# A change to a kernel

A Trainium2 kernel in raw Bass. Each change is traced through the code before it is run; then its result is given, and at the end why.

## The inputs

From the reference program:

~~~python
D_MODEL = 1024
BATCH = 1
SEQ = 512
DEPTH = 1
HEAD_DIM = 64
BLOCK = 128
RMS_EPS = 1e-6
SUBLN_EPS = 1e-5
A_HEADS = 4
A_QK = A_HEADS * 2 * HEAD_DIM
A_WIDTH = A_HEADS * 2 * HEAD_DIM
B_HEADS = 8
B_KV_HEADS = 2
B_GROUP = B_HEADS // B_KV_HEADS
B_WIDTH = B_HEADS * HEAD_DIM
B_KV = B_KV_HEADS * HEAD_DIM
WINDOW = 128
C_HEADS = 8
C_WIDTH = C_HEADS * HEAD_DIM
N_BRANCH = 3
SPLITS = (A_QK, A_QK, A_WIDTH, A_WIDTH,
          B_WIDTH, B_KV, B_KV, B_WIDTH,
          C_WIDTH, C_WIDTH, C_WIDTH, C_HEADS, C_WIDTH,
          N_BRANCH * D_MODEL)
D_IN = sum(SPLITS)
D_MIX = D_MODEL
RG_WIDTH = 3 * D_MIX // 8
HG_WIDTH = 3 * D_MIX // 8
SC_WIDTH = D_MIX - RG_WIDTH - HG_WIDTH
RG_HEADS = RG_WIDTH // HEAD_DIM
HG_HEADS = HG_WIDTH // HEAD_DIM
RG_CONV = 4
SC_CONV = 3
FFN_CONV = 3
RG_C = 8.0
HG_CHUNK = 64
D_FF = 2816
PLE_DIM = 256
EPS = 1e-6
N_PROJ = sum(PROJ_SIZES)
PROJ_SPLITS = [int(s) for s in np.cumsum(PROJ_SIZES)[:-1]]
_drawn_inputs = setup_inputs
def setup_inputs(seed=0):
    out = dict(first_inputs(seed))
    for name, value in second_inputs(seed + 1).items():
        if name != "x":
            out[name + "_2"] = value
    return out
def setup_inputs(seed=0):
    import zlib
    import numpy as np
    out = dict(_drawn_inputs(seed))
    spreads = {}
    factors = {'b_forget': 4.293,
     'lambda_k1': 5.141,
     'lambda_q2': 5.392,
     'subln_gain': 3.149,
     'sinks': 5.693,
     'rg_b_r_2': 23.66,
     'rg_b_i_2': 8.0,
     'mix_out_gain_2': 4.162,
     'norm_ffn_gain_2': 4.993,
     'final_norm_gain_2': 8.078}
    for name, (base, spread) in spreads.items():
        noise = np.random.default_rng([zlib.crc32(name.encode()), seed]).standard_normal(out[name].shape)
        drawn = base * np.exp(spread * noise) if base else spread * noise
        out[name] = __import__('jax').numpy.asarray(drawn.astype(out[name].dtype))
    for name, factor in factors.items():
        out[name] = (out[name] * factor).astype(out[name].dtype)
    return out
~~~

## The kernel

This version passes the check below. Parts that the changes do not touch are left out, as marked.

~~~python
import math
from contextlib import ExitStack
import numpy as np
import concourse.bass as bass
from concourse import mybir
F32 = mybir.dt.float32
F32R = mybir.dt.float32r
U8 = mybir.dt.uint8
ALU = mybir.AluOpType
ACT = mybir.ActivationFunctionType
P = 128
T = 512
H = T // 2
KD = 8
BLK = 4
# ... lines 16 to 24 left out
NR, NS, LOOK = 5, 6, 5
# ... lines 26 to 45 left out
    at = 0
# ... lines 47 to 58 left out
        mat, (one, two) = "win", (gm_col(*x) for x in PAIRS[p])
    elif p < NUP:
        mat, one, two = "ffn_up", P * UPS[p - NGATE], 2816 + P * UPS[p - NGATE]
    else:
        mat, one, two = "ffn_dn", 2 * P * (p - NUP), 2 * P * (p - NUP) + P
# ... lines 64 to 141 left out
class Plan:
    def __init__(self):
        self.steps = []
        self.loads = plan_units()
        self.offset = np.concatenate([[0], np.cumsum([sum(b[3] for b in u) for u in self.loads])])
# ... lines 147 to 164 left out
        self.bank, self.before, self.holder, self.turn = {}, {}, {}, {}
# ... lines 166 to 199 left out
        self.before[tile] = self.holder.get(bank)
# ... lines 201 to 203 left out
    def split_to(self, last):
        while self.split_next <= min(last, len(self.units) - 1):
            factor = self.units[self.split_next][1]
            if factor and factor[1] == "S2" and NGATE <= factor[0] < NUP:
                self.take_any(("sx", factor[0]))
                self.take_any(("sz", factor[0]))
            self.add("split", self.split_next)
            self.split_next += 1
    def enter(self, mat, k, col):
        u, _, begins, _ = self.where[mat, k, col]
        if begins:
            self.split_to(u + LOOK)
# ... lines 216 to 282 left out
    def pair(self, p):
# ... lines 284 to 286 left out
        for x in FACTORS:
            if not (NGATE <= p < NUP and x == "S2"):
                self.split_to(self.unit_of[p, x] + LOOK)
            self.add("product7", p, x)
            if NGATE <= p < NUP and x == "S2":
                j = UPS[p - NGATE] - 1
                self.split_to(self.unit_of[p, x] + NS)
# ... lines 294 to 306 left out
            self.slots += 1
            for n, u in enumerate(us):
                self.slot_of[u] = slot, n * wd
            self.slot_before[us[0]] = self.slot_user.get(slot)
            self.slot_user[slot] = us[-1]
            self.take("S", ("turn", *us[0]))
            self.add("turn", *us)
    def stages(self):
        add, take = self.add, self.take
# ... lines 316 to 321 stand in the diff
            add("square", k)
        for m in range(4):
            take("main", ("kC", m))
        for k in range(KD):
            self.enter("win", k, KC)
            add("kC", k)
        take("S", ("norm1",))
        add("norm1")
        for m in range(4):
            add("kC_out", m)
        self.tile("S", ("qC", 0))
# ... lines 333 to 336 left out
        self.tile("S", ("qC", 1))
# ... lines 338 to 343 left out
        for k in range(KD):
            self.enter("win", k, VC)
            add("vC", k)
            add("x_norm", k)
# ... lines 348 to 351 left out
        def sums(i):
# ... lines 353 to 355 left out
            if i in (3, 5):
                add("parts", "kC" if i == 3 else "qC", 0)
# ... lines 358 to 361 left out
        def parts(i, order):
            if i in order:
                add("parts", *order[i])
        self.tile("last2", ("qC", 3), between=lambda i: parts(i, {1: ("kC", 1), 4: ("qC", 1)}))
# ... lines 366 to 370 left out
        for name in ("kA", "qA"):
            for t in range(4):
                self.tile("first2", (name, t), between=self.slot if (name, t) != ("kA", 0) else lambda i: parts(
# ... lines 374 to 396 left out
        def gate(name, y, t):
# ... lines 398 to 400 left out
            add("gate_out", name, t)
# ... lines 402 to 407 left out
        add("masks_in")
# ... lines 409 to 411 left out
        for t in range(4):
# ... lines 413 to 417 left out
            if t == 2:
                add("t_parts", 0, 0)
        for t in range(4):
            gate("gateB", "yB", t)
            if t == 0:
                add("t_parts", 0, 1)
# ... lines 424 to 429 left out
        add("t_parts", 0, 2)
        for i, (d, n) in enumerate(TURN):
# ... lines 432 to 444 left out
            if i == 3:
                add("t_parts", 0, 3)
# ... lines 447 to 460 left out
    def second(self, add, take):
# ... lines 462 to 469 left out
        add("begin2")
# ... lines 471 to 576 left out
        for j in range(NPAIR):
# ... lines 578 to 581 left out
            for half in range(2):
# ... lines 583 to 588 left out
                if half and j + 1 in UPS:
                    self.split_to(self.unit_of[NGATE + UPS.index(j + 1), "S4"])
# ... lines 591 to 603 left out
                elif j in sums_of:
                    add("t_parts", 3, sums_of[j])
# ... lines 606 to 751 left out
    def up(self, name, *points, by=1):
        self.count[name] = self.count.get(name, 0) + by
        for p in points:
            self.made[p] = (name, self.count[name])
        return self.handles.get(name), by
    def at(self, *point):
        if self.points is None:
            return None, 1
        name, value = self.points.get(point, (None, 1))
        return self.handles.get(name), value
    def last(self, name):
        return self.handles.get(name), self.count[name]
class Engine:
    def __init__(self, do):
        self.do, self.passed = do, {}
    def wait_ge(self, handle, value):
        if handle is not None and self.passed.get(handle.name, 0) < value:
            self.passed[handle.name] = value
            self.do.wait_ge(handle, value)
# ... lines 771 to 776 left out
def build(nc, wall, xT, pT, vec, cst, cu8, rgw, out):
    plan = Plan()
    where, units, bank, before = plan.where, plan.units, plan.bank, plan.before
# ... lines 780 to 799 left out
    loads = plan.loads
# ... lines 801 to 803 left out
    with ExitStack() as ctx:
        base = 16512
        place = {}
        def tensor_at(name, shape, dt, off):
            return nc.alloc_sbuf_tensor_at(name, shape, dt, offset=off)
# ... lines 809 to 822 left out
        raw = [ar(f"raw{i}", BLK * P + 8) for i in range(NR)]
        whi = [ar(f"whi{i}", BLK * P + 8, F32R) for i in range(NS)]
        wlo = [ar(f"wlo{i}", BLK * P + 8, F32R) for i in range(NS)]
# ... lines 826 to 838 left out
        eps6, eps5, one = SM[:, 0:1], SM[:, 1:2], SM[:, 2:3]
# ... lines 840 to 955 left out
        PL = tensor_at("PL", [P, 2 * T], F32R, ffn_work + 16 * T)
# ... lines 957 to 976 left out
            return x.rearrange("p (b two) -> p b two", two=2)
        def far_buffer(h, p, s):
            return (p + s) % 4 if h == 128 else (2 * p + s) % 4
        def totals_at(h, p, i):
            o = TOTALS[h] + T // h * p + i
            return totals[:, o:o + 1]
        names = ["landed_gain", "landed_vec", "landed_cst", "landed_masks", "landed_sums", "landed_decay", "landed_rgw", "landed_p",
                 *(f"landed_raw{i}" for i in range(NR)), *(f"landed_x{i}" for i in range(KD)),
                 *(f"landed_xr{i}" for i in range(2)),
# ... lines 986 to 992 stand in the diff
        def up(name, *points):
            return book.up(name, *points)
        def landing(name, *points):
            return book.up(name, *points, by=16)
        def at(*point):
            return book.at(*point)
        def last(name):
            return book.last(name)
        def follow(table):
            for name, *i in plan.steps:
                if name in table:
                    table[name](*i)
        def tensor(pe):
# ... lines 1006 to 1014 left out
            def proj(tile, mat, col, k, start, stop, ends):
                if tile[0] == "up":
# ... lines 1017 to 1022 left out
                hi, lo, b = whi[u % NS][:, o:o + P], wlo[u % NS][:, o:o + P], ps(*tile)
                if start:
                    free(tile)
                pe.wait_ge(*at("whi", u))
# ... lines 1027 to 1035 left out
            def begin():
# ... lines 1037 to 1039 left out
            def product7(p, x):
                u = plan.unit_of[p, x]
                hi, lo = whi[u % NS], wlo[u % NS]
# ... lines 1043 to 1072 left out
                pe.wait_ge(*at("whi", u))
# ... lines 1074 to 1092 left out
            def kc_tiles(k):
# ... lines 1094 to 1103 left out
                pe.wait_ge(*at("whi", u))
                pe.wait_ge(*at("m_hi", k))
                term(whi, mh, k == 0, False)
                pe.wait_ge(*at("m_lo", k))
                term(whi, ml, False, False)
                pe.wait_ge(*at("wlo", u))
                term(wlo, mh, False, k == KD - 1).then_inc(*up("proj", ("used", u), *[("full", ("kC", 3))] * (k == KD - 1)))
            def first_sums():
                free(("norm1",))
                pe.wait_ge(*at("sq_sum"))
                pe.wait_ge(*at("cst"))
                pe.do.matmul(ps("norm1"), ones, acc, start=True, stop=True).then_inc(*up("summed", ("full", ("norm1",))))
# ... lines 1116 to 1122 left out
            def vc_tiles(k):
                u = where["win", k, VC][0]
                hi, lo = whi[u % NS], wlo[u % NS]
                for m in range(4):
# ... lines 1127 to 1130 left out
                    pe.wait_ge(*at("whi", u))
# ... lines 1132 to 1140 left out
            def token_tiles(name, col, nb, k, his, los):
                u = where["win2" if name == "bv" else "win", k, col][0]
                hi, lo = whi[u % NS][:, 0:nb * P], wlo[u % NS][:, 0:nb * P]
                for m in range(4):
# ... lines 1145 to 1148 left out
                    pe.wait_ge(*at("whi", u))
# ... lines 1150 to 1202 left out
            def turn(*units):
                tile = ("turn", *units[0])
                free(tile)
                for u in units:
                    p = Pr[soft[(*u, 0)] % 6]
                    o = plan.slot_of[u][1]
# ... lines 1209 to 1212 left out
            def values(kind, h, i):
# ... lines 1214 to 1220 left out
                for j in range(n):
                    for kd, hd, _ in us:
                        slot, at_col = plan.slot_of[kd, hd, i]
# ... lines 1224 to 1351 left out
            def half_tile(half, d):
# ... lines 1353 to 1355 left out
                for k in range(KD):
                    u, o, _, _ = where["ple_g", k, P * d]
                    hi, lo = whi[u % NS][:, o:o + P], wlo[u % NS][:, o:o + P]
                    pe.wait_ge(*at("whi", u))
# ... lines 1360 to 1381 left out
            follow({"begin": begin, "product7": product7, "proj": proj, "kC": kc_tiles, "norm1": first_sums,
# ... lines 1383 to 1391 left out
        def scalar(a):
            def tables(name):
                a.do.preload_act_table_set(name)
            def begin():
                a.do.dma_start(VECS[:, 0:KD], vec[:, 0:KD]).then_inc(*landing("landed_gain", ("gain",)))
                tables(LNEXP)
            def free_bank(tile):
                if before[tile] is not None:
# ... lines 1400 to 1405 stand in the diff
                    a.wait_ge(*at("raw", load))
                elif factor[1] == "S2" and kind(factor[0]) == "up":
                    p = factor[0]
                    for tile, y in ((("sx", p), "A21"), (("sz", p), "A11")):
                        m = plan.load_of[p, y]
                        a.wait_ge(*at("raw", m))
                        free_bank(tile)
                        a.do.activation(ps(*tile), raw[m % NR][:, 0:T], ACT.Copy).then_inc(
# ... lines 1414 to 1421 left out
                a.do.activation(whi[u % NS][:, 0:n], x, ACT.Copy).then_inc(*up("whi", ("whi", u)))
# ... lines 1423 to 1443 left out
            def t_parts(g, kp):
# ... lines 1445 to 1488 left out
            def norm1():
                tables(LNEXP)
                a.wait_ge(*at("full", ("norm1",)))
                a.wait_ge(*at("set"))
                rsqrt(rst, ps("norm1"), eps6, 1.0 / 1024, ("empty", ("norm1",))).then_inc(*up("a_norm", ("rst",)))
            def x_norm(k):
# ... lines 1495 to 1515 left out
            def parts(name, t):
# ... lines 1517 to 1547 left out
            def turn(*units):
# ... lines 1549 to 1551 left out
                if plan.slot_before[units[0]]:
                    a.wait_ge(*at("values", plan.slot_before[units[0]]))
                a.do.activation(PTr[plan.slot_of[units[0]][0]][:, 0:wd], ps(*tile)[:, 0:wd], ACT.Copy).then_inc(
# ... lines 1555 to 1570 left out
            def gate_out(name, t):
# ... lines 1572 to 1581 left out
            def gm_out(d, j):
                a.wait_ge(*at("full", ("gm", d, j)))
                a.wait_ge(*at("masks_in"))
# ... lines 1585 to 1835 left out
            follow({"begin": begin, "split": split, "t_sums": t_sums, "t_parts": t_parts, "product7": product7, "first": first, "square": square,
                    "lambda": lam_exp, "norm1": norm1, "x_norm": x_norm,
                    "vC_out": vc_out, "sums": sums, "decay": decay, "parts": parts, "out": out_tile, "vA_out": va_out, "scores": scores, "turn": turn,
                    "vB": vb_out, "values": values, "late": late, "gate_out": gate_out, "gm_out": gm_out,
# ... lines 1840 to 1848 left out
        def vector(v):
            def mul(dst, x, y, *points, name="v_out"):
                v.do.tensor_tensor(dst, x, y, ALU.mult).then_inc(*up(name, *points))
            def add(dst, x, y, *points, name="v_out"):
                v.do.tensor_tensor(dst, x, y, ALU.add).then_inc(*up(name, *points))
            def affine(dst, x, s1, s2, op0, op1, *points, name="v_small"):
# ... lines 1855 to 1858 left out
            def fused(dst, x, s, y, op0, op1, *points, name="v_out"):
                v.do.scalar_tensor_tensor(out=dst, in0=x, scalar=s, in1=y, op0=op0, op1=op1).then_inc(
                    *up(name, *points))
            def begin():
                v.do.memset(HH[:, 0:T].bitcast(F32), 1.0).then_inc(*up("v_set", ("warm",)))
                v.do.memset(AK[:, :].bitcast(F32), 0.0).then_inc(*up("v_set", ("decay_zeros",)))
                for x, value in ((eps6, 1e-6), (eps5, 1e-5), (one, 1.0)):
                    v.do.memset(x, value).then_inc(*up("v_set", ("set",)))
            def first(k):
                v.wait_ge(*at("gain"))
                v.wait_ge(*at("x", k))
                v.wait_ge(*at("m_hi", k))
                fused(ml[k], xk[k], vecs("norm_gain", k), mh[k].bitcast(F32), ALU.mult, ALU.subtract, ("m_lo", k),
                      name="v_lo")
            def square(k):
                if k:
                    v.wait_ge(*at("sq", k))
                    if k > 1:
# ... lines 1877 to 1882 stand in the diff
                sums = sums_at(p)
                arrived = {y: raw[plan.load_of[p, y] % NR][:, 0:T] for y in ("A11", "A12", "A21", "A22")}
                def weights(name, one, two, op):
                    v.do.tensor_tensor(sums[name], one, two, op).then_inc(*up("v_s7", ("s7", p, name)))
                def buffer_free(name):
                    if sum_before[p, name]:
                        v.wait_ge(*at("wlo", plan.unit_of[sum_before[p, name]]))
                if kind(p) == "up":
                    w, bx, bz = plan.unit_of[p, "S2"], ps("sx", p), ps("sz", p)
                    if x == "S2":
                        v.wait_ge(*at("raw", plan.load_of[p, "A22"]))
# ... lines 1894 to 1899 left out
                    elif x == "S3":
# ... lines 1901 to 1903 left out
                        v.wait_ge(*at("whi", w))
                        v.wait_ge(*at("s7", p, "S2"))
                        v.do.tensor_tensor(wlo[w % NS][:, 0:T], bz, whi[w % NS][:, 0:T].bitcast(F32),
                                           ALU.subtract).then_inc(*up("v_lo", ("wlo", w)))
                    elif x == "S4":
                        v.wait_ge(*at("raw", plan.load_of[p, "A12"]))
# ... lines 1910 to 1914 left out
                if x == "S2":
                    for y in ("A22", "A21"):
                        v.wait_ge(*at("raw", plan.load_of[p, y]))
                    buffer_free("S1")
                    weights("S1", arrived["A21"], arrived["A22"], ALU.add)
                    v.wait_ge(*at("raw", plan.load_of[p, "A11"]))
# ... lines 1921 to 1926 left out
                elif x == "A12":
                    w = plan.unit_of[p, "S3"]
                    v.wait_ge(*at("whi", w))
                    v.do.tensor_tensor(wlo[w % NS][:, 0:T], sums["S3"], whi[w % NS][:, 0:T].bitcast(F32),
                                       ALU.subtract).then_inc(*up("v_lo", ("wlo", w)))
                elif x == "S4":
                    v.wait_ge(*at("raw", plan.load_of[p, "A12"]))
                    v.wait_ge(*at("wlo", plan.unit_of[p, "S1"]))
# ... lines 1935 to 2056 left out
            def lam_dots():
                lv = VEC["lam_vec"][0]
                v.wait_ge(*at("vec"))
                for j in range(2):
                    v.do.tensor_tensor_reduce(
                        THr[0][:, 64 * j:64 * j + 64], VECS[:, lv + 128 * j:lv + 128 * j + 64],
                        VECS[:, lv + 128 * j + 64:lv + 128 * j + 128], 1.0, 0.0, ALU.mult, ALU.add,
                        SM[:, 10 + j:11 + j]).then_inc(*up("v_small", ("lam_dot", j)))
                v.wait_ge(*at("lam_exp"))
                v.do.tensor_tensor(SM[:, 14:15], SM[:, 12:13], SM[:, 13:14], ALU.subtract).then_inc(*up("v_small"))
                v.wait_ge(*last("v_small"))
# ... lines 2068 to 2070 left out
            def norm1():
                v.wait_ge(*at("rst"))
                affine(rst8, rst, 0.125, None, ALU.mult, None, ("rst8",), name="v_norm")
# ... lines 2074 to 2076 left out
            def columns1():
                v.wait_ge(*at("full", ("columns1",)))
                v.do.tensor_copy(rcol, ps("columns1")[:, 0:4]).then_inc(
                    *up("v_small", ("rcol",), ("empty", ("columns1",))))
            def out_tile(name, t):
# ... lines 2082 to 2085 left out
                elif name in ("qB", "kB"):
                    v.wait_ge(*at("head_hi", name, t))
                    fused(head_l[name, t], ps(name, t), 0.125 if name == "qB" else 1.0, head_h[name, t].bitcast(F32),
                          ALU.mult, ALU.subtract, ("head_lo", name, t), ("empty", (name, t)), name="v_lo")
            def x_norm(k):
# ... lines 2091 to 2094 left out
                fused(sqs[k % 2], xk[k], vecs("norm_gain", k), rst, ALU.mult, ALU.mult, ("x_normed", k), name="v_norm")
                for n in {2: (1,), 4: (3,), 6: (5,), 7: (7,)}.get(k, ()):
                    v.wait_ge(*at("x_hi", n))
                    v.do.tensor_tensor(hl[n], sqs[n % 2], hh[n].bitcast(F32), ALU.subtract).then_inc(
                        *up("v_lo", ("x_lo", n)))
            def forget_copies():
                for m in range(4):
                    v.wait_ge(*at("full", ("vC", m)))
                    v.do.tensor_copy(CQ[:, 8 * m:8 * m + 8], ps("vF", m)[:, 256:264]).then_inc(
                        *up("v_small", ("fc", m)))
            def sums():
                fx, fn, fa = (GMs[i][0:8, :] for i in range(3))
                v.wait_ge(*at("full", ("sums",)))
                mul(fx, ps("sums")[0:8, :], rst[0:8, :], ("empty", ("sums",)), name="v_small")
                v.wait_ge(*last("v_small"))
                affine(fx, fx, VECS[0:8, VEC["b_forget"][0]:VEC["b_forget"][0] + 1], None, ALU.add, None)
                v.wait_ge(*last("v_small"))
                affine(fn, fx, 0.0, None, ALU.min, None)
                v.wait_ge(*last("v_small"))
                fused(fa, fn, -2.0, fx, ALU.mult, ALU.add, ("forget_abs",), name="v_small")
                v.wait_ge(*at("forget_ln"))
                v.do.tensor_tensor(fn, fn, fa, ALU.subtract).then_inc(*up("v_small"))
                v.wait_ge(*last("v_small"))
                v.do.tensor_tensor_scan(cT[0:8, :], ones[0:8, 0:1].to_broadcast([8, T]), fn, 0.0, ALU.mult,
                                        ALU.add).then_inc(*up("v_small", ("c",)))
            def decay():
                v.wait_ge(*at("cum_hi"))
                v.wait_ge(*at("c"))
                for x, sign in enumerate((1.0, -1.0)):
                    c = slice(T * x, T * x + T)
                    fused(cum_l[:, c], cT[0:8, :], sign, cum_h[:, c].bitcast(F32), ALU.mult, ALU.subtract,
                          ("cum_lo",), name="v_lo")
            def pre(kind, h, i):
                if kind != "C" and i == 0:
                    n = bias_of[kind, h, i]
                    if kind == "A":
                        affine(Br[n % 2], DA, 2.0 ** (-2 * (h + 1)), None, ALU.mult, None, ("bias", n), name="v_soft")
                    else:
                        affine(Br[n % 2][:, 0:256], DB, 2.0 ** -(h + 1), None, ALU.mult, None, ("bias", n),
                               name="v_soft")
            def scores(kind, h, i):
# ... lines 2136 to 2142 left out
                for m in range(2 if kind == "A" else 1):
# ... lines 2144 to 2148 left out
                    v.do.tensor_tensor_reduce(Pr[s % 6][:, 0:wd], ps("scores", *u, m)[:, 0:wd], bias, -1.0, -LOWEST,
                                              ALU.add, ALU.min, stat(u, 0 if kind == "B" else 4 * m + 1)).then_inc(
                        *up("v_soft", ("empty", ("scores", *u, m)), *[most] * (kind != "B")))
                    if kind == "B":
                        v.wait_ge(*last("v_soft"))
                        v.do.tensor_tensor(stat(u, 1), stat(u, 0), no_sink[:, h:h + 1], ALU.min).then_inc(
                            *up("v_soft", most))
            def normal(kind, h, i):
# ... lines 2157 to 2159 left out
                if kind == "A":
                    p1 = Pr[soft[(*u, 1)] % 6][:, 0:wd]
                    v.wait_ge(*at("exp", u, 0))
                    v.do.reciprocal(stat(u, 3), stat(u, 2)).then_inc(*up("v_soft"))
                    v.wait_ge(*at("exp", u, 1))
                    v.do.reciprocal(stat(u, 7), stat(u, 6)).then_inc(*up("v_soft"))
                    v.wait_ge(*last("v_soft"))
                    v.wait_ge(*at("lam"))
                    affine(p1, p1, stat(u, 7), lam, ALU.mult, ALU.mult, name="v_soft")
                    v.wait_ge(*last("v_soft"))
# ... lines 2170 to 2173 left out
                if kind == "B":
                    v.wait_ge(*at("exp_sink", u))
                    add(stat(u, 5), stat(u, 2), stat(u, 4), name="v_soft")
                    v.wait_ge(*last("v_soft"))
                    total = stat(u, 5)
                v.do.reciprocal(stat(u, 3), total).then_inc(*up("v_soft"))
                v.wait_ge(*last("v_soft"))
# ... lines 2181 to 2192 left out
            def gate_out(name, t):
# ... lines 2194 to 2196 left out
                v.wait_ge(*last("v_gate"))
                v.wait_ge(*at("y" + n, t))
                fused(th, th, 0.5, yout[n][t], ALU.mult, ALU.mult, ("gated", name, t), name="v_gate")
            def rg_const():
                sl, nn, la = SM[:, 24:27], SM[:, 27:30], vecs("rg_lam", 0, 3)
                affine(nn, la, 0.0, None, ALU.min, None)
                v.wait_ge(*last("v_small"))
# ... lines 2204 to 2208 left out
                v.do.tensor_tensor(sl, sl, nn, ALU.subtract).then_inc(*up("v_small"))
                v.wait_ge(*last("v_small"))
                affine(SM[:, 30:33], sl, 4.0, None, ALU.mult, None)
                v.wait_ge(*last("v_small"))
# ... lines 2213 to 2215 left out
                v.do.reciprocal(tot, lb).then_inc(*up("v_small"))
                v.wait_ge(*last("v_small"))
                mul(lb, lb, tot, name="v_small")
                v.wait_ge(*last("v_small"))
                v.do.tensor_tensor(lbv, lb, lb, ALU.subtract).then_inc(*up("v_small"))
                v.wait_ge(*last("v_small"))
                affine(olbh, lbv, -0.5, 0.5, ALU.mult, ALU.add, ("lb",))
            def up_out(n, d):
# ... lines 2224 to 2227 left out
                fused(g, g, 1.0, ps("up", n, d), ALU.add, ALU.mult, ("empty", ("up", n, d)), name="v_up")
                if n != "c":
                    v.wait_ge(*last("v_up"))
# ... lines 2231 to 2237 left out
            def wo_out(d):
# ... lines 2239 to 2241 left out
                v.wait_ge(*last("v_out"))
# ... lines 2243 to 2252 left out
            def begin2():
                for z in ZP:
                    v.wait_ge(*at("full", ("wo", 7)))
                    v.do.memset(z[:, 0:16], 0.0).then_inc(*up("v_set", ("zp",)))
            def norms2():
                v.wait_ge(*at("r1"))
                mul(r3, r1, r1, name="v_norm")
                v.wait_ge(*last("v_norm"))
# ... lines 2261 to 2272 left out
            def columns2():
                v.wait_ge(*at("full", ("columns2",)))
                v.do.tensor_copy(rcol2, ps("columns2")[:, 0:4]).then_inc(
                    *up("v_small", ("rcol2",), ("empty", ("columns2",))))
            def bq_out(t):
                v.wait_ge(*at("full", ("bq", t)))
                mul(third(gs, t), ps("bq", t), r3, ("bq", t), ("empty", ("bq", t)), name="v_hg")
            def decays():
                f, k, kd = (blocks(x[:, :], 1) for x in (F3, k3, kd3))
                v.wait_ge(*at("k", 2))
                mul(totals[:, 0:768].rearrange("p (b r) -> p b r", r=1), f[:, :, 0, :], f[:, :, 1, :], name="v_hg")
                mul(kd[:, :, 0, :], k[:, :, 0, :], f[:, :, 1, :], name="v_hg")
                v.wait_ge(*last("v_hg"))
                v.wait_ge(*at("kd_copied"))
                kd = blocks(kd3[:, :], 2)[:, :, 0, :]
                mul(kd, kd, spread_pairs(2, 1, 2), ("kd", 4), name="v_hg")
                for h in (2, 4, 8, 16, 32, 64):
                    o = TOTALS[2 * h]
                    x = pairs_of(h)
                    v.wait_ge(*last("v_hg"))
                    mul(totals[:, o:o + 3 * T // (2 * h)], x[:, :, 0], x[:, :, 1], ("totals", 2 * h), name="v_hg")
            def query(t):
                f, q, qd = (blocks(third(x, t), 1) for x in (F3, q3, qd3))
                v.wait_ge(*at("q_tanh", t))
                fused(third(q3, t), third(q3, t), 1.0, third(gs, t), ALU.add, ALU.mult, ("q", t), name="v_hg")
                v.wait_ge(*last("v_hg"))
                fused(qd[:, :, 0, :], q[:, :, 0, :], 0.0625, f[:, :, 0, :], ALU.mult, ALU.mult, name="v_hg")
                fused(qd[:, :, 1, :], q[:, :, 1, :], 0.0625,
                      totals[:, 256 * t:256 * t + 256].rearrange("p (b r) -> p b r", r=1), ALU.mult, ALU.mult,
                      name="v_hg")
                v.wait_ge(*last("v_hg"))
                qd = blocks(third(qd3, t), 2)[:, :, 1, :]
                mul(qd, qd, spread_pairs(2, 0, 2, t), ("qd", 4, t), name="v_hg")
# ... lines 2306 to 2308 left out
            def log_sums():
                x = logs[:, :].rearrange("p (b r) -> p b r", r=8)
                v.wait_ge(*at("logf"))
                for dst, i, j in ((0, 2, 3), (5, 4, 5), (2, 0, 1), (6, 5, 6), (7, 6, 7)):
                    if dst in (2, 6, 7):
                        v.wait_ge(*last("v_hg"))
                    add(x[:, :, dst], x[:, :, i], x[:, :, j], ("log_sums",), name="v_hg")
            def base_near(part):
                x = logs[:, :].rearrange("p (b r) -> p b r", r=8)
                if part == 0:
# ... lines 2319 to 2321 left out
                    mul(kb, kk, blocks(logs[:, :], 4)[:, :, 1, :], ("base_k_near",), name="v_hg")
                qb, q = (y[:, :].rearrange("p (b r) -> p b r", r=8) for y in (base_q, q3))
                for t, i in ((0, 2),) if part == 0 else ((1, 0), (2, 3)):
                    fused(qb[:, :, t], q[:, :, t], 0.0625, x[:, :, i], ALU.mult, ALU.mult, ("base_q_near",), name="v_hg")
            def level(h, p):
# ... lines 2327 to 2331 left out
                if h == 128:
                    mul(x[:, 384:512], x[:, 384:512], totals_at(h, p, 2).to_broadcast([P, P]), ("qd", 256, p),
                        name="v_hg")
                    return
                x = blocks(x, h)[:, :, 1, :]
                mul(x, x, spread_pairs(h, 0, h, p), ("qd", 2 * h, p), name="v_hg")
            def merge(h):
# ... lines 2339 to 2341 left out
                v.wait_ge(*at("masks_in"))
# ... lines 2343 to 2361 left out
            def conv(z, dst, cw, taps, start, bias=None):
                lead = 16 - (taps - 1)
                if bias is None:
                    affine(dst, z[:, 16:16 + T], VECS[:, cw + taps - 1:cw + taps], None, ALU.mult, None, name="v_conv")
                else:
                    affine(dst, z[:, 16:16 + T], VECS[:, cw + taps - 1:cw + taps], bias, ALU.mult, ALU.add,
                           name="v_conv")
                for j in range(taps - 1):
                    v.wait_ge(*last("v_conv"))
                    fused(dst, z[:, lead + j:lead + j + T], VECS[:, cw + j:cw + j + 1], dst, ALU.mult, ALU.add,
                          *[start] * (j == taps - 2), name="v_conv")
            def au_out(t):
# ... lines 2374 to 2376 left out
                mul(z[:, 16:16 + T], ps("au", t), r3, ("empty", ("au", t)), name="v_conv")
                v.wait_ge(*last("v_conv"))
                conv(z, third(U3, t), VEC["rg_cw"][0] + 4 * t, 4, ("au", t), vecs("rg_cb", t))
            def rg_decay(t):
                b, u, g = third(B3, t), third(U3, t), third(G3, t)
                v.wait_ge(*at("rg_tanh", t, 1))
                fused(b, b, 1.0, u, ALU.add, ALU.mult, ("rg_in", t), name="v_gate")
                v.wait_ge(*at("rg_a2", t))
                fused(g, u, 1.0, g, ALU.add, ALU.mult, ("rg_beta", t), name="v_gate")
            def rg_scan(t):
                b = third(B3, t)
                v.wait_ge(*at("rg_root"))
                mul(b, b, third(G3, t), name="v_gate")
                v.wait_ge(*last("v_gate"))
                v.do.tensor_tensor_scan(third(U3, t), third(A3, t), b, 0.0, ALU.mult, ALU.add).then_inc(
                    *up("v_gate", ("rg", t)))
            def cc_out(t):
                v.wait_ge(*at("full", ("cc", t)))
                v.wait_ge(*at("r6"))
                mul(scc[t], ps("cc", t), r6, ("cc", t), ("empty", ("cc", t)), name="v_conv")
            def cv_out(t):
# ... lines 2398 to 2400 left out
                mul(z[:, 16:16 + T], ps("cv", t), scc[t], ("empty", ("cv", t)), name="v_conv")
                v.wait_ge(*last("v_conv"))
                conv(z, scy[t], VEC["sc_cw"][0] + 3 * t, 3, ("cv", t))
            def bg_out(t):
# ... lines 2405 to 2407 left out
                mul(x, ps("bg", t), r3, ("bg", t), ("empty", ("bg", t)), name="v_gate")
                v.wait_ge(*at("bg_tanh", t))
                fused(g, g, 1.0, x, ALU.add, ALU.mult, ("gs", t), name="v_gate")
# ... lines 2411 to 2413 left out
            def ag_out(t):
# ... lines 2415 to 2417 left out
                mul(g, ps("ag", t), r3, ("ag", t), ("empty", ("ag", t)), name="v_gate")
                v.wait_ge(*at("ag_square", t))
                fused(x, x, 1.0 / 0.044715, g, ALU.add, ALU.mult, ("ag_cube", t), name="v_gate")
                v.wait_ge(*at("ag_tanh", t))
                fused(g, x, 1.0, g, ALU.add, ALU.mult, name="v_gate")
                v.wait_ge(*last("v_gate"))
                fused(u, u, 0.5, g, ALU.mult, ALU.mult, ("rg_y", t), name="v_gate")
            def cb_out(t):
                v.wait_ge(*at("full", ("cb", t)))
                v.wait_ge(*at("cv_scaled", t))
                mul(scy[t], ps("cb", t), scy[t], ("cb", t), ("empty", ("cb", t)), name="v_conv")
# ... lines 2429 to 2432 left out
            def head_out(k):
                src = third(U3, k) if k < 3 else third(k3, k - 3) if k < 6 else scy[k - 6]
                dst, sq = src, third(G3, k) if k < 3 else None if k < 6 else scc[k - 6]
                if 3 <= k < 6:
                    v.wait_ge(*at("mix_hi", k))
                    v.do.tensor_tensor(mixl[k], dst, mixh[k].bitcast(F32), ALU.subtract).then_inc(
                        *up("v_lo", ("mix_lo", k)))
# ... lines 2440 to 2442 left out
            def wout_out(d):
# ... lines 2444 to 2446 left out
                v.wait_ge(*last("v_out"))
                v.wait_ge(*at("h3_hi", d))
                fused(hl[d], xk[d], vecs("ffn_norm", d), hh[d].bitcast(F32), ALU.mult, ALU.subtract, ("h3_lo", d),
                      name="v_lo")
                if 0 < d < KD - 1:
                    v.wait_ge(*at("sq3", d))
                    add(acc3, acc3, sq3[(d - 1) % 2], ("sum3_step", d), ("sum3",), name="v_sq")
# ... lines 2454 to 2457 left out
            def scaled(half, j):
# ... lines 2459 to 2464 left out
                mul(b, b, rff, ("scaled", half, j), name="v_conv")
            def taps(half, j):
                b, o, w = ps("ffn", half, j), cv[(3 * j + 2 * half) % 6], VEC["ffn_cw"][0] + 3 * (NPAIR * half + j)
                v.wait_ge(*at("tap", half, j))
                for i in (1, 0):
                    d = 2 - i
                    fused(o[:, d:T], b[:, 0:T - d], VECS[:, w + i:w + i + 1], o[:, d:T], ALU.mult, ALU.add,
                          *[("conv", half, j)] * (i == 0), *[("empty", ("ffn", 1, j))] * (half and i == 0),
                          name="v_conv")
                    v.wait_ge(*last("v_conv"))
            def swish(j):
                b = ps("ffn", 0, j)
                v.wait_ge(*at("ffn_tanh", j))
                fused(b, b, 1.0, cv[3 * j % 6], ALU.add, ALU.mult, ("swish", j), name="v_gate")
            def product(j):
# ... lines 2480 to 2483 left out
                fused(o, o, 0.5, ps("ffn", 0, j), ALU.mult, ALU.mult, ("product", j), ("empty", ("ffn", 0, j)),
                      name="v_gate")
            def p_in():
                v.wait_ge(*at("p"))
                v.wait_ge(*at("p_hi", 0))
                v.do.tensor_tensor(PL[:, :], PR[:, :], PH[:, :].bitcast(F32), ALU.subtract).then_inc(
                    *up("v_lo", ("p_lo", 0), ("p_lo", 1)))
# ... lines 2491 to 2494 left out
            def embed(d, half):
# ... lines 2496 to 2498 left out
                if (d, half) == (7, 1):
                    v.wait_ge(*at("pg_gate"))
                    mul(y, y, PP[7][:, c], name="v_gate")
                    v.wait_ge(*last("v_gate"))
                    add(xk[7][:, c], y, xk[7][:, c], ("embedded", 7, 1), name="v_gate")
# ... lines 2504 to 2506 left out
                fused(y, y, 1.0, PP[d][:, c], ALU.add, ALU.mult, name="v_gate")
                v.wait_ge(*last("v_gate"))
                v.wait_ge(*at("h4_lo", d))
                fused(xk[d][:, c], y, 0.5, xk[d][:, c], ALU.mult, ALU.add, ("embedded", d, half), name="v_gate")
                if 0 < d < 6:
                    v.wait_ge(*at("sq4", d))
                    add(acc4, acc4, sq4[(d - 1) % 2], ("sum4_step", d), ("sum4",), name="v_sq")
            def last_square(d):
                if d == 7:
                    v.wait_ge(*at("embedded", 7, 1))
                    mul(sq4[1][:, H:T], xk[7][:, H:T], xk[7][:, H:T], ("sq67", 7, 1), name="v_sq")
            def half_out(half):
                c, r = slice(H * half, H * half + H), ps("norm4", half)[:, 0:H]
                v.wait_ge(*at("rs4_bank", half))
                for d in range(KD):
                    if (d, half) == (3, 0):
                        v.wait_ge(*at("full", ("pg", 7, 1)))
                        affine(t4[9 % 4][:, 0:H], ps("pg", 7, 1)[:, 0:H], -44.0, None, ALU.max, None, ("pg_bounded",),
                               ("empty", ("pg", 7, 1)), name="v_gate")
# ... lines 2526 to 2530 left out
            follow({"begin": begin, "split": split, "t_sums": t_sums, "product7": product7, "first": first, "square": square,
                    "lambda": lam_dots, "norm1": norm1, "kC_out": kc_out,
                    "columns1": columns1, "out": out_tile, "x_norm": x_norm, "fc": forget_copies, "sums": sums,
                    "decay": decay, "pre": pre, "scores": scores, "normal": normal, "values": values,
                    "late": late, "gate_out": gate_out, "rg_const": rg_const, "up_out": up_out, "merged": merged,
                    "x_again": x_again, "wo_out": wo_out, "begin2": begin2, "norms2": norms2, "bf_out": bf_out,
# ... lines 2537 to 2542 left out
        def pool(g):
            def lower(lo, x, hi, name, point):
                g.do.tensor_tensor(lo, x, hi.bitcast(F32), ALU.subtract).then_inc(*up(name, point))
            def split(u):
                load, factor = units[u]
                if load is not None:
                    n = int(plan.offset[load + 1] - plan.offset[load])
                    x = raw[load % NR][:, 0:n]
                    g.wait_ge(*at("raw", load))
# ... lines 2552 to 2554 left out
                    n, x = T, sums_at(factor[0])[factor[1]]
                    g.wait_ge(*at("s7", *factor))
                g.wait_ge(*at("whi", u))
                lower(wlo[u % NS][:, 0:n], x, whi[u % NS][:, 0:n], "wlo", ("wlo", u))
            def t_parts(i, kp):
                g.wait_ge(*at("t_hi", i, kp))
                for half in range(2):
                    lo, x, hi = (y[kp][:, T * half:T * half + T] for y in
                                 {0: (TL7, TS7, TH7), 1: (TL8, TS8, TH8), 3: (TLU, TSU, THU)}[i])
# ... lines 2564 to 2569 stand in the diff
                    g.do.memset(AK[r:r + 2, :].bitcast(F32), 1.0).then_inc(*up("g_set", ("decay_ones",)))
                g.wait_ge(*last("g_set"))
            def parts(name, t):
                g.wait_ge(*at("head_hi", name, t))
                lower(head_l[name, t], (kC if name == "kC" else qC)[t], head_h[name, t], "g_lo", ("head_lo", name, t))
            def x_norm(k):
                if k % 2:
                    return
                g.wait_ge(*at("x_hi", k))
                lower(hl[k], sqs[k % 2], hh[k], "g_lo", ("x_lo", k))
            def gate_out(name, t):
                n, th = name[-1], THr[thread[name, t] % 3]
                g.wait_ge(*at("y_hi" + n, t))
                lower(ylo[n, t], th, yhi[n, t], "g_lo", ("y_lo" + n, t))
            def masks_in():
                g.wait_ge(*at("masks"))
                g.do.tensor_copy(CU8[:, :], MF[:, :]).then_inc(*up("g_set", ("masks_in",)))
            def norms2():
                g.wait_ge(*at("r3"))
                g.do.tensor_tensor(r6, r3, r3, ALU.mult).then_inc(*up("g_set", ("r6",)))
            def begin2():
                g.wait_ge(*at("full", ("wo", 7)))
                g.do.memset(ST[:, :], 0.0).then_inc(*up("g_set", ("st_zero",)))
                for x, value in ((up_log, BALANCE), (down_log, -BALANCE), (half_log, -1)):
                    g.do.memset(x, value * math.log(2.0)).then_inc(*up("g_set", ("mid_set",)))
# ... lines 2595 to 2622 left out
                g.wait_ge(*at("f_hi", j))
                lower(FL[j], cv[(3 * j + 2) % 6], FH[j], "g_lo", ("f_lo", j))
            def h4(d):
                g.wait_ge(*at("h4_hi", d))
                lower(hl[d], xk[d], hh[d], "g_lo", ("h4_lo", d))
            def half_out(half):
                c = slice(H * half, H * half + H)
                g.wait_ge(*at("rs4", half))
                for d in LAST_POOL[half]:
# ... lines 2632 to 2638 stand in the diff
            freed = {}
            for u, (n, factor) in enumerate(units):
                if n is not None:
                    freed[n] = [("wlo", u)]
                if factor and factor[1] == "A12":
                    p = factor[0]
                    freed[plan.load_of[p, "A21"]] = [("s_copied", p, "A21") if kind(p) == "up" else ("s7", p, "S3")]
                    freed[plan.load_of[p, "A11"]].append(("s7", p, "S3"))
                    freed[plan.load_of[p, "A22"]].append(("s7", p, "S1"))
                    freed[n].append(("s7", p, "S4"))
            issued = [0]
            def load_to(last):
                while issued[0] <= min(last, len(loads) - 1):
                    n = issued[0]
                    issued[0] += 1
                    w = int(plan.offset[n + 1] - plan.offset[n])
# ... lines 2655 to 2657 left out
                    s.do.dma_start(raw[n % NR][:, 0:w], wall[:, int(plan.offset[n]):int(plan.offset[n + 1])]).then_inc(
                        *landing(f"landed_raw{n % NR}", ("raw", n)))
            def begin():
# ... lines 2661 to 2688 left out
            def begin2():
# ... lines 2690 to 2707 left out
            follow({"split": lambda u: load_to(plan.last_load[u] + NR), "begin": begin, "decay": decay, "masks": masks,
                    "x_again": x_again, "begin2": begin2, "p_in": p_in, "half_out": half_out, "end": end})
# ... lines 2710 to 2797 left out
~~~

## The check

Each version is built for the chip and then run in the instruction-level simulator with its race detector on. The run must end, and the outputs must be finite and agree with the reference within bounds. A version can fail by a data race, a semaphore race, a deadlock, NaN or inf, wrong values, a read of memory that it has not written, or a refusal by the build. The simulator fills memory that was never written with NaN and refuses most reads of bytes that still belong to an earlier tile.

## Change 1, to the kernel above

~~~diff
--- before.py
+++ after.py
@@ -316,6 +316,8 @@
         self.ready = set()
         add("begin")
         for k in range(KD):
+            if k <= LOOK and k == 0:
+                self.split_to(k)
             add("first", k)
             if k <= LOOK:
                 self.split_to(k)
@@ -986,7 +988,7 @@
                  *(f"stored{i}" for i in range(2)),
                  "proj", "product", "small", "scored", "turned", "valued", "hgrn", "summed",
                  "whi", "xhi", "a_out", "a_exp", "a_turn", "a_norm", "a_gate", "a_small", "a_hg",
-                 "v_set", "v_lo", "v_sq", "v_norm", "v_out", "v_small", "v_soft", "v_gate", "v_up", "v_conv", "v_hg",
+                 "v_set", "v_hi", "v_lo", "v_sq", "v_norm", "v_out", "v_small", "v_soft", "v_gate", "v_up", "v_conv", "v_hg",
                  "v_merge", "v_mix", "v_t7", "v_s7", "v_c7", "a_tap", "a_t7", "g_t7", "a_c7", "wlo", "g_lo", "g_set", "g_hg", "g_res"]
         handles = {n: ctx.enter_context(nc.semaphore(n)) for n in names}
         book = Ledger({}, None)
@@ -1400,6 +1402,8 @@
                     a.wait_ge(*at("empty", before[tile]))
             def split(u):
                 load, factor = units[u]
+                if u == 0:
+                    return
                 if load is not None:
                     n = int(plan.offset[load + 1] - plan.offset[load])
                     x = raw[load % NR][:, 0:n]
@@ -1877,6 +1881,10 @@
                         v.wait_ge(*last("v_sq"))
                     add(acc, acc, sqs[(k - 1) % 2], ("sq_step", k), *[("sq_sum",)] * (k == KD - 1), name="v_sq")
             def split(u):
+                if u == 0:
+                    n = int(plan.offset[1])
+                    v.wait_ge(*at("raw", 0))
+                    v.do.tensor_copy(whi[0][:, 0:n], raw[0][:, 0:n]).then_inc(*up("v_hi", ("whi", 0)))
                 if units[u][1] is None:
                     return
                 p, x = units[u][1]
@@ -2564,6 +2572,7 @@
                     lower(lo, x, hi, "g_t7", ("t_lo", i, kp))
             def begin():
                 g.do.memset(AQ[:, :].bitcast(F32), 1.0).then_inc(*up("g_set", ("decay_ones",)))
+            def norm1():
                 g.wait_ge(*at("decay_zeros"))
                 for r in (0, 64):
                     g.wait_ge(*last("g_set"))
@@ -2632,7 +2641,7 @@
                     g.wait_ge(*at("x_final", d))
                     g.do.tensor_tensor(PP[d][:, c], PP[d][:, c], rs4[:, c], ALU.mult).then_inc(
                         *up("g_res", ("final", d, half)))
-            follow({"begin": begin, "split": split, "t_parts": t_parts, "parts": parts, "x_norm": x_norm, "gate_out": gate_out, "masks_in": masks_in, "begin2": begin2,
+            follow({"begin": begin, "split": split, "norm1": norm1, "t_parts": t_parts, "parts": parts, "x_norm": x_norm, "gate_out": gate_out, "masks_in": masks_in, "begin2": begin2,
                     "norms2": norms2, "level": level, "cv_out": cv_out, "residual": residual,
                     "head_out": head_out, "product": product, "h4": h4, "half_out": half_out})
         def sync(s):
~~~

### Trace

1. The hunks, in order.
- Hunk 1 (`stages`): for `k == 0`, `self.split_to(0)` runs before `add("first", 0)`. Touches the step order and `split_next`.
- Hunk 2: a new semaphore name, `v_hi`.
- Hunk 3 (scalar `split`): returns at once for `u == 0`. Removes the wait on `("raw", load)`, the `activation` into `whi[0]` and one increment of `whi`.
- Hunk 4 (vector `split`): for `u == 0`, waits on `("raw", 0)`, copies `raw[0][:, 0:n]` into `whi[0][:, 0:n]`, increments `v_hi` under the point `("whi", 0)`.
- Hunks 5 and 6 (pool): `begin` keeps the `AQ` memset. The wait on `decay_zeros`, the two `AK` memsets and the closing wait become `norm1`, entered in the `follow` table.

2. Step order. Is `("split", 0)` added twice? `split_to` loops `while self.split_next <= min(last, ...)` and does `self.split_next += 1`. The new call adds `("split", 0)` and leaves `split_next` at 1; the old call at k=0 finds 1 <= 0 false. The list becomes begin, split 0, first 0, square 0, first 1, split 1, square 1. At k=5 split 5 is added as before; k=6 and k=7 exceed `LOOK`. Only split 0 and first 0 swap places.

3. Ledger. `up` stores `self.made[p] = (name, self.count[name])` and `at` looks up by point. `("whi", 0)` now resolves to `v_hi` at value 1, and `("whi", u)` for u >= 1 drops by one on `whi`, consistently for producers and waiters. `v_hi` has a single increment, so its wait can be met one way only. The Trainium skill's page "Trainium Kernel Development and Optimization" gives 256 semaphores per core, and some of those are reserved; the printed list comes to about 70 names, so one more fits.

4. The new copy. Is `n` right? The scalar form is `plan.offset[load + 1] - plan.offset[load]`; `offset` begins with `[0]`, so for load 0 it equals `plan.offset[1]`. That `units[0]` names load 0 is set in omitted lines; the pool's `split(0)` uses the same `load`. The read of `raw[0]` follows `v.wait_ge(*at("raw", 0))`, a `landing` of 16, the full DMA count. Both operands are SBUF and of equal shape. The source is float32 and `whi` is `F32R`. VectorE already writes `wlo[w % NS][:, 0:T]`, also `F32R`, by `tensor_tensor`. The Trainium skill does not say whether `tensor_copy` rounds into float32r as the activation copy does. If it rounds, `lower` computes `wlo = x - hi` from the stored value and the pair sums to `x`; if it stores all bits, `wlo` is zero and `hi` is `x`. Either way the stored hi plus the stored lo equals the weight.

5. Readers of `whi[0]`. TensorE: `pe.wait_ge(*at("whi", u))` precedes `term(whi, mh, ...)`. Pool: `g.wait_ge(*at("whi", u))` precedes `lower(wlo[u % NS]...)`. Both now wait on `v_hi`. These two are covered.

6. Next writer of `whi[0]`. With NS = 6 it is ScalarE's `split(6)`. The first write came from ScalarE before and comes from VectorE now; an explicit order is needed. The slot wait of scalar `split` stands in omitted lines 1414 to 1421. The printed code raises `("used", u)` on the last `term(wlo, mh, ...)`, which follows the waits on `("whi", 0)` and `("wlo", 0)`. Any order that already protected TensorE's read of unit 0 from the overwrite therefore also lies after the vector copy.

7. Next writer of `raw[0]`. With NR = 5 it is load 5. `freed[n] = [("wlo", u)]` names `("wlo", 0)`; the wait itself is in omitted lines 2655 to 2657. The pool's `wlo` increment follows its wait on `("whi", 0)`, which fires on completion of the vector copy. The new reader finishes before the slot is refilled.

8. Neighbours on VectorE. Before the copy: memsets to `HH`, `AK`, `SM`; after it: `first(0)` writing `ml[0]`. None names `raw[0]` or `whi[0]`. After the copy `units[0][1] is None` returns, given that the first unit feeds `kC` and no product.

9. Waits lost on ScalarE. `a.wait_ge(*at("raw", load))` for load 0 goes, along with the only scalar read of that load. The next use of `landed_raw0` on ScalarE is load 5, value 32, with its own wait. A slot wait has no earlier user for u = 0.

10. Deadlock from the swap? VectorE now waits on `("raw", 0)` before `first(0)`. On the sync engine the loads come from `begin` or from `load_to(plan.last_load[u] + NR)` at split 0, and `first` is not in its table, so its order is unchanged. `load_to` issues loads in rising order: load 0 goes out before load 5 blocks on `("wlo", 0)`. The chain raw 0, vector copy, pool `lower`, load 5 has no loop. The x loads sit in omitted `begin`, which precedes split 0. ScalarE's `first(0)` raises `m_hi` without a split ahead of it.

11. Pool `norm1`. `follow` calls `table[name](*i)` and `add("norm1")` carries no index, matching `def norm1():`. It is added once in the printed plan. The pool order becomes the `AQ` memset (`g_set` 1), the splits entered up to the `kC` loop, then `norm1`: wait `decay_zeros`, wait `g_set` >= 1, memset rows 0:2 (2), wait 2, memset rows 64:66 (3), wait 3. The wait on `decay_zeros` still orders the ones after VectorE's zero fill of `AK`. `made[("decay_ones",)]` is overwritten by each `up`, ending at 3 as before, since splits increment `wlo` only and `masks_in` comes later (value 4).

12. Who waits for the ones? The `decay` steps; their waits are omitted. The point `decay_ones` exists for them. Could such a waiter block the pool's earlier splits? Those splits need `raw` loads and `whi` copies issued at steps before `norm1`; `decay` follows the `vC` and `sums` steps, later in the list. No cycle forms. Could a reader have relied on the pool's closing wait instead? Pool increments after `norm1` (`x_lo`, `head_lo`, later `wlo`) still follow `g.wait_ge(*last("g_set"))`, and the `vC` matmuls that precede `sums` wait, from k = 1 on, on `wlo` units split after it. The indirect order survives as well.

13. The closing wait of `begin` no longer stands between the `AQ` memset and pool `split(0)`. The Trainium skill's page "GPSIMD Engine Reference" warns that consecutive Pool instructions are no barrier between cores, which matters only where one reads what the other wrote. `split(0)` touches `raw[0]`, `whi[0]`, `wlo[0]`, none of them `AQ` by name, so nothing is shared.

14. Weighing. No step found an unordered access, an unmet wait or an unwritten read. The riskiest new access is the vector `tensor_copy` into `whi[0]`: its input is closed by `v.wait_ge(*at("raw", 0))`, its readers by the waits on `("whi", u)`, and the refill of `raw[0]` by `freed[n] = [("wlo", u)]`. The remaining doubt is the float32r destination of `tensor_copy` and the omitted `decay` waits. The version is expected to pass.

Verdict before the run: it passes the check (chance of passing: 85 in 100).

### Result

The version passed the check. It also gave the right result on a Trainium2 chip.

## Why change 1 passed

A near version failed with a data race:

~~~text
RaceCondition: Serialization hazard (Pool instruction with Q7 core 0 writing SBUF partitions 64-79 then Pool instruction with Q7 core 4 writing SBUF partitions 64-79): the earlier instruction is Pool instruction #21 and engine Pool is only synchronized with Pool instructions through #20 when the current instruction issues; two Q7 cores both reading, or both writing, the same 16 SBUF partitions at the same time can corrupt data and hang the Pool engine (seen on trn2 hardware). Make the Pool engine wait for the earlier instruction's completion before it issues the current one.
Earlier instruction:
[cut]
~~~

From that version to this one:

~~~diff
--- before.py
+++ after.py
@@ -2578,4 +2578,5 @@
                     g.wait_ge(*last("g_set"))
                     g.do.memset(AK[r:r + 2, :].bitcast(F32), 1.0).then_inc(*up("g_set", ("decay_ones",)))
+                g.wait_ge(*last("g_set"))
             def parts(name, t):
                 g.wait_ge(*at("head_hi", name, t))
~~~

The weak place is the end of the pool's new `norm1`. The change moves the `AK` memsets out of `begin` and in among the pool's later work. The second memset, `AK[r:r + 2, :]` with r = 64, starts at partition 64, so Q7 core 0 writes rows 64:66, in the group of partitions 64-79. The next Pool compute instruction, likely a `lower` over all partitions from start 0, has core 4 writing those same partitions. The line `g.wait_ge(*last("g_set"))` after the loop holds the engine until that memset completes (`g_set` at 3). It closed `begin` in the original and moved with the block.

The near version lacks only that line. Its message names core 0, then core 4, writing partitions 64-79, with the engine synchronized through #20 and #21 not waited for. The last wait in the loop covers the r = 0 memset, so #21 is the r = 64 memset. The later instruction is cut from the message and is likely the next `lower`. The rule comes from the message: two cores both reading or both writing the same 16 partitions need a completion wait, even on different tensors. It is real on trn2.

The `AQ` memset lost its immediate wait safely, likely because it starts at partition 0 like `lower`, so each core keeps its own partitions; `AQ`'s shape is not printed.

The trace in hindsight. The pass was reached without the partition rule. Step 11 counted the closing wait (`g_set` 3) and step 12 saw later pool work behind it, but neither named its job.

Step 13 is false: "matters only where one reads what the other wrote". Two cores both writing the same 16 partitions is a hazard across different tensors.



Steps 4, 6, 7, 8, 10 and 12 rested on left-out lines. The simulator and chip runs settle the float32r `tensor_copy`; the simulator run settles the `decay` waits.

To carry over. When a Pool instruction whose operand starts at a nonzero partition is moved, check that a wait that covers its completion, or an explicit drain, stands before the next Pool instruction in which another Q7 core also writes the 16 partitions it writes, or also reads the 16 partitions it reads, even in a different tensor.
